# A change to a kernel

A Trainium2 kernel in raw Bass. Each change is traced through the code before it is run; then its result is given, and at the end why.

## The inputs

From the reference program:

~~~python
D_MODEL = 1024
BATCH = 1
SEQ = 1024
DEPTH = 1
PLE_DIM = 256
D_POOL = D_MODEL // 2
POOL_WINDOWS = (2, 4, 8, 16)
N_POOL_GROUPS = len(POOL_WINDOWS)
POOL_GROUP_DIM = D_POOL // N_POOL_GROUPS
SB_HEADS = 8
SB_HEAD_DIM = 64
D_SB = SB_HEADS * SB_HEAD_DIM
Q_BLOCK = 128
D_FF = ((8 * D_MODEL // 3 + 255) // 256) * 256
D_IN = D_POOL + 3 * D_SB + 2 * D_MODEL
RMS_EPS = 1e-6
ML_H = 4
ML_HD = D_MODEL // 8
ML_W = ML_H * ML_HD
ML_CONV = 4
ML_CHUNK = 64
ATT_H = 8
ATT_KV = 2
ATT_HD = 64
ATT_W = ATT_H * ATT_HD
WINDOW = 128
ATT_BLOCK = WINDOW
ROPE_THETA = 10000.0
MIX_W = ML_W + ATT_W
IN_COLS = 4 * ML_W + 2 * ML_H + ATT_W + 2 * ATT_KV * ATT_HD
D_FF_2 = 2816
FFN_CONV = 3
N_MOD = 6
_drawn_inputs = setup_inputs
def setup_inputs(seed=0):
    out = dict(first_inputs(seed))
    for name, value in second_inputs(seed + 1).items():
        if name != "x":
            out[name + "_2"] = value
    return out
def setup_inputs(seed=0):
    import zlib
    import numpy as np
    out = dict(_drawn_inputs(seed))
    spreads = {}
    factors = {'norm_mix': 4.479,
     'pool_scale': 6.354,
     'norm_ffn': 4.471,
     'norm_ple': 200.0,
     'norm_final': 2.759,
     'pre_mix_g_2': 3.991,
     'ml_conv_b_2': 64.0,
     'ml_i_b_2': 200.0,
     'ml_norm_g_2': 24.983,
     'attn_sinks_2': 51.912,
     'attn_norm_g_2': 15.416,
     'post_mix_g_2': 10.343,
     'pre_ffn_g_2': 2.919,
     'ffn_conv_b_2': 7.697,
     'post_ffn_g_2': 11.192}
    for name, (base, spread) in spreads.items():
        noise = np.random.default_rng([zlib.crc32(name.encode()), seed]).standard_normal(out[name].shape)
        drawn = base * np.exp(spread * noise) if base else spread * noise
        out[name] = __import__('jax').numpy.asarray(drawn.astype(out[name].dtype))
    for name, factor in factors.items():
        out[name] = (out[name] * factor).astype(out[name].dtype)
    return out
~~~

## The kernel

This version passes the check below. Parts that the changes do not touch are left out, as marked.

~~~python
from contextlib import ExitStack
import numpy as np
import concourse.bass as bass
from concourse import mybir
F32 = mybir.dt.float32
F32R = mybir.dt.float32r
BF16 = mybir.dt.bfloat16
ACT = mybir.ActivationFunctionType
ALU = mybir.AluOpType
AX = mybir.AxisListType
P = 128
T = 1024
D = 1024
KD = D // P
NB = T // P
HALF = 512
NH = T // HALF
# ... lines 18 to 22 left out
SB_DIM = 64
D_FF = 2816
KF = D_FF // P
PLE = 256
ML_H, ML_D = 4, 128
ML_CONV = 4
AT_H, AT_KV, AT_DIM = 8, 2, 64
FFN_CONV = 3
FFN_GROUP = 2
EXACT_FROM = 16.0
VEC = {}
def _columns():
    at = 0
# ... lines 36 to 51 left out
def constants():
# ... lines 53 to 61 left out
    k2 = np.arange(2 * P)[None, :]
    put("band_neg", np.where((k2 > p) & (k2 <= p + P), 0.0, NEG).astype(np.float32))
    put("later_neg", np.where(p > j, NEG, 0.0).astype(np.float32))
    half = AT_DIM // 2
# ... lines 66 to 78 left out
class Queue:
    def __init__(self, sem):
        self.sem, self.count, self.steps, self.passed = sem, 0, [], {}
    def wait(self, *tokens):
        for t in tokens:
            if t is None:
                continue
            if isinstance(t, list):
                self.wait(*t)
            elif self.passed.get(id(t[0]), 0) < t[1]:
                self.passed[id(t[0])] = t[1]
                self.steps.append(("wait", t[0], t[1]))
    def do(self, step, *tokens):
        self.wait(*tokens)
        self.steps.append(("do", step, None))
    def mark(self, step, *tokens):
        self.wait(*tokens)
        self.count += 1
        self.steps.append(("do", step, (self.sem, 1)))
        return (self.sem, self.count)
    def now(self):
        return (self.sem, self.count) if self.count else None
    def play(self, engine):
        for kind, a, b in self.steps:
            if kind == "wait":
                engine.wait_ge(a, b)
            else:
                made = a(engine)
                if b is not None:
                    made.then_inc(b[0], b[1])
class Buf:
    def __init__(self, ap, busy=None):
        self.ap, self.ready, self.busy = ap, [], list(busy or [])
    def written(self, *tokens):
        self.ready, self.busy = list(tokens), []
    def used(self, *tokens):
        self.busy += tokens
class Ring:
    def __init__(self, bufs):
        self.bufs, self.at = bufs, 0
    def take(self):
        b = self.bufs[self.at % len(self.bufs)]
        self.at += 1
        return b
def two_blocks(nc, io, stages=99):
    with ExitStack() as ctx:
        def sb_in(scope, name, shape, dt=F32):
            return scope.enter_context(nc.sbuf_tensor(name, shape, dt))
# ... lines 127 to 131 left out
        act = Queue(sem("s_scalar"))
        dve = Queue(sem("s_vector"))
        pe = Queue(sem("s_tensor"))
        pool = Queue(sem("s_gpsimd"))
        class Dma:
            def __init__(self, name):
                self.sem, self.count = sem(name), 0
            def start(self, queue, out, in_, *tokens):
                queue.wait(*tokens)
# ... lines 141 to 155 left out
        tmp_mem = sb("tmp_mem", [P, 2, T])
        norm_row = Buf(sb("norm_row", [P, T])[:, :])
        h_hi = sb("h_hi", [P, KD, T], F32R)
        h_lo = sb("h_lo", [P, KD, T], F32R)
        psum_mem = ctx.enter_context(nc.psum_tensor("psum_mem", [P, 8, HALF], F32))
        tmps = Ring([Buf(tmp_mem[:, i, :]) for i in range(2)])
        banks = [Buf(psum_mem[:, b, :]) for b in range(8)]
        class Pair:
            def __init__(self, i):
                self.i = i
                self.ap = psum_mem[:, 2 * i:2 * i + 2, :].rearrange("p a b -> p (a b)")
            @property
            def busy(self):
                return banks[2 * self.i].busy + banks[2 * self.i + 1].busy
            def half(self, n):
                return psum_mem[:, 2 * self.i + n, :]
            def written(self, *tokens):
                for b in (2 * self.i, 2 * self.i + 1):
                    banks[b].written(*tokens)
            @property
            def ready(self):
                return banks[2 * self.i].ready
            def used(self, *tokens):
                for b in (2 * self.i, 2 * self.i + 1):
                    banks[b].used(*tokens)
        pairs = Ring([Pair(i) for i in range(4)])
        def const(name, n=P, rows=P):
            return consts[0:rows, CONST[name]:CONST[name] + n]
# ... lines 184 to 187 left out
        def a_act(out, in_, func, *w, bias=0.0, scale=1.0):
            return act.mark(lambda e: e.activation(out, in_, func, bias=bias, scale=scale), *w)
        def a_copy(out, in_, *w):
            return act.mark(lambda e: e.copy(out, in_), *w)
        def v_copy(out, in_, *w):
            return dve.mark(lambda e: e.tensor_copy(out, in_), *w)
        def v_tt(out, a, b, op, *w):
            return dve.mark(lambda e: e.tensor_tensor(out, a, b, op), *w)
        def v_ts(out, a, s1, op0, *w, s2=None, op1=None):
            if op1 is None:
                return dve.mark(lambda e: e.tensor_scalar(out, a, s1, None, op0), *w)
            return dve.mark(lambda e: e.tensor_scalar(out, a, s1, s2, op0, op1), *w)
        def v_stt(out, a, s, b, op0, op1, *w):
            return dve.mark(lambda e: e.scalar_tensor_tensor(out=out, in0=a, scalar=s, in1=b, op0=op0, op1=op1), *w)
        def g_tt(out, a, b, op, *w):
            return pool.mark(lambda e: e.tensor_tensor(out, a, b, op), *w)
        def mm(out, lhsT, rhs, start, stop, *w):
            pe.do(lambda e: e.matmul(out, lhsT, rhs, start=start, stop=stop, skip_group_check=True), *w)
        def mm_mark(out, lhsT, rhs, start, stop, *w):
            return pe.mark(lambda e: e.matmul(out, lhsT, rhs, start=start, stop=stop, skip_group_check=True), *w)
        def transpose(out, in_, *w, rows=P):
            ident = consts[0:rows, CONST["ident"]:CONST["ident"] + rows]
            return pe.mark(lambda e: e.transpose(out, in_, ident), *w)
        def split(hi, lo, src, *w, bias=None):
            if bias is None:
                t_hi = a_copy(hi, src, *w)
                t_lo = v_tt(lo, src, hi.bitcast(F32), ALU.subtract, t_hi)
            else:
                t_hi = a_act(hi, src, ACT.Identity, *w, bias=bias)
                t_lo = v_stt(lo, src, bias, hi.bitcast(F32), ALU.add, ALU.subtract, t_hi)
            return [t_hi, t_lo]
# ... lines 219 to 263 left out
        class Weights:
            def __init__(self):
                self.raw = [Buf(w_raw[:, i, :]) for i in range(2)]
                self.dma = [Dma(f"w_load{i}") for i in range(2)]
                self.hi = [Buf(w_hi[:, i, :]) for i in range(2)]
                self.lo = [Buf(w_lo[:, i, :]) for i in range(2)]
                self.loaded = self.cut = self.taken = 0
            def load(self):
# ... lines 272 to 276 left out
                t = load(self.dma[i], self.raw[i].ap[:, 0:width], units[n][1], self.raw[i].busy)
                self.raw[i].written(t)
            def split(self):
                n, i = self.cut, self.cut % 2
                if n >= len(units):
                    return
                self.load()
                self.cut += 1
                width = units[n][1].shape[-1]
                raw, hi, lo = self.raw[i], self.hi[i], self.lo[i]
                t_hi = a_copy(hi.ap[:, 0:width], raw.ap[:, 0:width], raw.ready, hi.busy)
                t_lo = g_tt(lo.ap[:, 0:width], raw.ap[:, 0:width], hi.ap[:, 0:width].bitcast(F32), ALU.subtract,
                            t_hi, raw.ready, lo.busy)
                raw.used(t_hi, t_lo)
                hi.written(t_hi)
                lo.written(t_lo)
            def take(self, name):
                n, i = self.taken, self.taken % 2
                assert units[n][0] == name, (units[n][0], name)
                self.taken += 1
                while self.cut < self.taken:
                    self.split()
                return self.hi[i], self.lo[i]
            def ahead(self):
                while self.cut < min(self.taken + 1, len(units)):
                    self.split()
        weights = Weights()
        def project_steps(out, unit, blocks, rhs, waits):
            hi, lo = unit
            mark = None
            n = len(blocks)
            for k, b in enumerate(blocks):
                w_h, w_l = hi.ap[:, b * P:(b + 1) * P], lo.ap[:, b * P:(b + 1) * P]
                x_h, x_l, ready = rhs[k]
                for part, (w, x) in enumerate(((w_h, x_h), (w_h, x_l), (w_l, x_h))):
                    for half in range(NH):
                        cols = slice(half * HALF, (half + 1) * HALF)
                        last = k == n - 1 and part == 2
                        args = (out.half(half), w, x[:, cols], k == 0 and part == 0, last,
                                waits, ready, lo.ready if part == 2 else hi.ready)
                        if last and half == NH - 1:
                            mark = mm_mark(*args)
                        else:
                            mm(*args)
                yield
            hi.used(mark)
            lo.used(mark)
            out.written(mark)
        def one(name, rhs, blocks=tuple(range(KD)), unit=None):
            out = pairs.take()
            if unit is None:
                unit = weights.take(name)
                weights.ahead()
            for _ in project_steps(out, unit, blocks, rhs, out.busy):
                pass
            return out, out.ready[0]
        def two(names, rhs):
            outs, steps = [], []
            for name in names:
                out = pairs.take()
                outs.append(out)
                steps.append(project_steps(out, weights.take(name), tuple(range(KD)), rhs, out.busy))
            for _ in range(KD):
                for st in steps:
                    next(st)
            for st in steps:
                for _ in st:
                    pass
            weights.ahead()
            return [(out, out.ready[0]) for out in outs]
# ... lines 347 to 352 left out
        t_ib = v_copy(ident_bf[:, :], const("ident"), t_const)
        t_cb = v_copy(causal_bf[:, :], const("causal_neg"), t_const)
        t_bb = v_copy(band_bf[:, :], const("band_neg", 2 * P), t_const)
        for q in (pe, act, dve, pool):
            q.wait(t_const, t_vec)
        pe.wait(t_ib, t_cb, t_bb)
        h_busy = [[] for _ in range(KD)]
        h_ready = [[] for _ in range(KD)]
        def h_rhs(ks=range(KD)):
            return [(h_hi[:, k, :], h_lo[:, k, :], h_ready[k]) for k in ks]
        def h_used(mark):
            for k in range(KD):
                h_busy[k].append(mark)
        class SquareSum:
# ... lines 367 to 369 left out
            def add(self, ap, ready, scale=1.0):
                row = self.row
                self.n += 1
                if self.n == 1 and not self.out:
                    self.total = t_sq = a_act(row.ap, ap, ACT.Square, ready, row.busy, scale=scale)
                    return t_sq
                t = tmps.take()
                t_sq = a_act(t.ap, ap, ACT.Square, ready, t.busy, scale=scale)
# ... lines 378 to 382 left out
                else:
                    add = v_tt if self.n >= KD - 1 else g_tt
# ... lines 385 to 387 left out
            def sum_partitions(self, out, ap, start, stop, *w):
                return [mm_mark(out.half(half), const("ones"), ap[:, half * HALF:(half + 1) * HALF], start, stop,
                                out.busy if start else None, *w) for half in range(NH)]
            def inverse(self, eps=EPS, total=None):
                row, total, out, square = self.row, total or self.total, self.out, tmps.take()
# ... lines 393 to 396 left out
                out.written(*total)
                eps_ap = eps_col[:, 0:1] if eps == EPS else eps_col[:, 1:2]
                marks, made = [], []
                for half in range(NH):
                    cols = slice(half * HALF, (half + 1) * HALF)
                    r, v, sq = row.ap[:, cols], out.half(half), square.ap[:, cols]
                    t = a_act(r, v, ACT.Ln, total[half], row.busy,
                              bias=eps_ap, scale=1.0 / D)
                    t_r = a_act(r, r, ACT.Exp, t, scale=-0.5)
                    t = a_act(sq, r, ACT.Square, t_r, square.busy, scale=(0.5 / D) ** 0.5)
                    t = v_stt(sq, v, D * eps, sq, ALU.add, ALU.mult, t)
                    marks.append(t)
                    made.append(dve.mark((lambda r, sq: lambda e: e.scalar_tensor_tensor(
                        out=r, in0=sq, scalar=1.5, in1=r, op0=ALU.subtract, op1=ALU.mult, reverse0=True))(r, sq), t))
                out.used(*marks)
                square.written(*marks)
                square.used(*made)
                row.written(*made)
        eps_col = sb("eps_col", [P, 2])
        t_eps = [dve.mark(lambda e: e.memset(eps_col[:, 0:1], EPS)),
                 dve.mark(lambda e: e.memset(eps_col[:, 1:2], EPS * EPS))]
        act.wait(t_eps)
        def scaled_to_h(k, c, g):
            t_hi = a_act(h_hi[:, k, :], c.ap, ACT.Copy, c.ready, h_busy[k], scale=g)
            t_lo = v_stt(h_lo[:, k, :], c.ap, g, h_hi[:, k, :].bitcast(F32), ALU.mult, ALU.subtract, t_hi,
                         h_busy[k])
            c.used(t_hi, t_lo)
            h_ready[k], h_busy[k] = [t_hi, t_lo], []
        def unscale(out, ps, *w, factor=1.0, rows=slice(0, P)):
            if factor == 1.0:
                t = v_tt(out, ps.ap[rows, :], norm_row.ap[rows, :], ALU.mult, norm_row.ready, *w)
            else:
                t = v_stt(out, ps.ap[rows, :], factor, norm_row.ap[rows, :], ALU.mult, ALU.mult, norm_row.ready, *w)
            norm_row.used(t)
            return t
        def normed_to_h(chunks, row, gains, shifts):
            for k, c in enumerate(chunks):
                t = tmps.take()
                t_h = v_stt(t.ap, c.ap, gains(k), row.ap, ALU.mult, ALU.mult, c.ready, row.ready, t.busy)
                c.used(t_h)
                t.written(t_h)
                made = split(h_hi[:, k, :], h_lo[:, k, :], t.ap, t_h, h_busy[k], bias=shifts(k))
                t.used(*made)
                h_ready[k], h_busy[k] = made, []
        def load_x(scope, name, source, busy):
            mem = sb_in(scope, name, [P, KD, T])
            chunks = []
            for k in range(KD):
                c = Buf(mem[:, k, :])
                c.written(load(dma_x[k], c.ap, source[k], busy))
                chunks.append(c)
            return chunks
        def finish(chunks):
            for k, c in enumerate(chunks):
                t = out_dma.start(sync, io["out"][k], c.ap, c.ready)
            sync.wait(t)
        weights.split()
        weights.split()
        scope = ExitStack()
        x = load_x(scope, "x_first", io["x"], None)
        total = SquareSum(norm_row)
        for k, c in enumerate(x):
            scaled_to_h(k, c, vec("norm_mix", k))
            c.used(total.add(c.ap, c.ready))
        first_qk = two(("w_qkv", "w_qkv"), h_rhs())
        total.inverse()
        scope.close()
        outer = ExitStack()
        yb_hi = sb_in(outer, "yb_hi", [P, 4, T], F32R)
        yb_lo = sb_in(outer, "yb_lo", [P, 4, T], F32R)
        attn = ExitStack()
        free = fence()
# ... lines 469 to 637 stand in the diff
        ya_hi = sb_in(outer, "ya_hi", [P, 4, T], F32R)
        ya_lo = sb_in(outer, "ya_lo", [P, 4, T], F32R)
        pool_scope = ExitStack()
        PAD = 16
        u_mem = [sb_in(pool_scope, f"u_mem{i}", [P, PAD + T]) for i in range(3)]
        pl_hi = [Buf(sb_in(pool_scope, f"pl_hi{i}", [P, T], F32R)[:, :]) for i in range(2)]
        pl_lo = [Buf(sb_in(pool_scope, f"pl_lo{i}", [P, T], F32R)[:, :]) for i in range(2)]
        t_zero = [dve.mark((lambda o: lambda e: e.memset(o, 0.0))(u[:, 0:PAD])) for u in u_mem]
        u_busy = []
        ya_ready = []
        def map_group(g):
            hi, lo = pl_hi[g % 2], pl_lo[g % 2]
            ps, mark = one("w_pool", [(hi.ap, lo.ap, [hi.ready, lo.ready])], (0,))
            hi.used(mark)
            lo.used(mark)
            s = tmps.take()
            t = v_ts(s.ap, ps.ap, vec("pool_scale", g), ALU.mult, mark, s.busy)
            ps.used(t)
            s.written(t)
            made = split(ya_hi[:, g, :], ya_lo[:, g, :], s.ap, t)
            s.used(*made)
            ya_ready.append(made)
        for g, window in enumerate(WINDOWS):
            ps, mark = one("w_u", h_rhs())
            h_used(mark)
            u, a, b = u_mem
            t = unscale(u[:, PAD:], ps, mark, u_busy)
            ps.used(t)
            src, width = u, 1
            dst = a
            t = v_tt(dst[:, PAD:], src[:, PAD:], src[:, PAD - 1:PAD - 1 + T], ALU.add, t, t_zero)
            width = 2
            while width < window:
                src, dst = dst, (b if dst is a else a)
                t = v_tt(dst[:, PAD:], src[:, PAD:], src[:, PAD - width:PAD - width + T], ALU.add, t)
                width *= 2
            s = tmps.take()
            t1 = v_ts(s.ap, dst[:, PAD:], 1.0 / window, ALU.mult, t, s.busy)
            t1 = v_tt(s.ap[:, 0:window], dst[:, PAD:PAD + window],
                      consts[:, CONST["inv_count"] + 16 * g:CONST["inv_count"] + 16 * g + window], ALU.mult, t1)
            t1 = v_tt(s.ap, s.ap, u[:, PAD:], ALU.subtract, t1)
            s.written(t1)
            hi, lo = pl_hi[g % 2], pl_lo[g % 2]
            made = split(hi.ap, lo.ap, s.ap, t1, hi.busy, lo.busy)
            s.used(*made)
            hi.written(made[0])
            lo.written(made[1])
            u_busy = made
            if g > 0:
                map_group(g - 1)
        merged_ready = []
        def merged_to_h(k):
            t_hi = a_copy(h_hi[:, k, :], merged[:, k, :], merged_ready[k], h_busy[k])
            sub = g_tt if k % 3 == 2 else v_tt
            t_lo = sub(h_lo[:, k, :], merged[:, k, :], h_hi[:, k, :].bitcast(F32), ALU.subtract, t_hi, h_busy[k],
                       merged_ready[k])
            h_ready[k], h_busy[k] = [t_hi, t_lo], []
        rhs_b = [(yb_hi[:, k, :], yb_lo[:, k, :], yb_split[k]) for k in range(4)]
        for m in range(KD):
            products = [one("w_ga", h_rhs()), one("w_gb", h_rhs())]
            h_used(products[1][1])
            if m == 0:
                map_group(3)
                pool_scope.close()
                free = fence()
                dve.wait(free)
                merged = sb_in(outer, "merged", [P, KD, T])
            gates = []
            for ps, mark in products:
                g = tmps.take()
                t = unscale(g.ap, ps, mark, g.busy)
                ps.used(t)
                t = a_act(g.ap, g.ap, ACT.Sigmoid, t)
# ... lines 711 to 717 left out
            ps, mark = one("w_ba", rhs_a, tuple(range(4)))
# ... lines 719 to 721 left out
            ps, mark = one("w_bb", rhs_b, tuple(range(4)))
            t2 = v_tt(g_b.ap, g_b.ap, ps.ap, ALU.mult, mark, g_b.ready)
            ps.used(t2)
            t3 = v_tt(merged[:, m, :], merged[:, m, :], g_b.ap, ALU.add, t, t2)
            g_b.used(t3)
            merged_ready.append(t3)
# ... lines 728 to 732 left out
        total = SquareSum(norm_row)
        for m in range(KD):
            ps, mark = one("w_out", h_rhs())
            h_used(mark)
# ... lines 737 to 746 left out
        def feed_forward(names, activate, add, start):
            with ExitStack() as s:
# ... lines 749 to 751 left out
                act.wait(free)
                dve.wait(free)
                ready = [[None] * FFN_GROUP for _ in range(2)]
                busy = [[], []]
                for g in range(n_groups + 1):
                    if g < n_groups:
                        side = g % 2
                        for i in range(FFN_GROUP):
                            t = activate(g * FFN_GROUP + i, start if g + i == 0 else None)
                            made = split(hid_hi[side][:, i, :], hid_lo[side][:, i, :], t.ap, t.ready, busy[side])
                            t.used(*made)
                            ready[side][i] = made
                    if g > 0:
                        side = (g - 1) % 2
                        rhs = [(hid_hi[side][:, i, :], hid_lo[side][:, i, :], ready[side][i])
                               for i in range(FFN_GROUP)]
                        for half in range(2):
                            unit = weights.take("w_down")
                            weights.ahead()
                            for mi in range(4):
                                m = 4 * half + mi
                                ps, mark = one("w_down", rhs, tuple(mi * FFN_GROUP + i for i in range(FFN_GROUP)), unit)
                                add(g - 1, m, ps, mark)
                        busy[side] = [mark]
        def gated_chunk(i, start):
            if start:
                (ps, mark), (ps2, mark2) = two(("w_gate", "w_up"), h_rhs())
                start()
            else:
                ps, mark = one("w_gate", h_rhs())
            h_used(mark)
            s = tmps.take()
            t = unscale(s.ap, ps, mark, s.busy)
            ps.used(t)
            t = a_act(s.ap, s.ap, ACT.Silu, t)
            t = v_tt(s.ap, s.ap, norm_row.ap, ALU.mult, norm_row.ready, t)
            norm_row.used(t)
            if not start:
                ps2, mark2 = one("w_up", h_rhs())
            h_used(mark2)
# ... lines 792 to 808 left out
        def cut_p(k):
            t = tmps.take()
            t_in = p_dma.start(sync, t.ap, io["p"][k], free, t.busy)
            made = split(p_hi[:, k, :], p_lo[:, k, :], t.ap, t_in)
            t.written(t_in)
            t.used(*made)
            rhs_p.append((p_hi[:, k, :], p_lo[:, k, :], made))
        ada = ExitStack()
        ada_raw = Ring([Buf(sb_in(ada, f"ada_raw{i}", [P, 1024])[:, :], free) for i in range(2)])
# ... lines 818 to 820 left out
        t_c = a_act(c_silu[:, :], vec("c", 0, KD), ACT.Silu, free)
        mod_ready = []
        def modulation_steps():
            for part in range(6):
                for k in range(KD):
                    n = part * KD + k
                    raw = ada_raw.take()
                    t = ada_dma[n % 2].start(sync, raw.ap, io["w_ada"][part, k], raw.busy)
                    raw.written(t)
                    if k == 0:
                        t = v_ts(ada_sum.ap, raw.ap, c_silu[:, 0:1], ALU.mult, t, t_c, ada_sum.busy)
                    else:
                        t = v_stt(ada_sum.ap, raw.ap, c_silu[:, k:k + 1], ada_sum.ap, ALU.mult, ALU.add, t,
                                  ada_sum.ready)
                    raw.used(t)
                    ada_sum.written(t)
                    yield
                out = pairs.take()
                for j in range(KD):
                    mark = mm_mark(out.ap[:, j:j + 1], ada_sum.ap[:, j * P:(j + 1) * P], const("ones", 1), True, True,
# ... lines 841 to 856 left out
        def park(chunks, ks=range(KD)):
            done = []
# ... lines 859 to 867 left out
        for _ in modulation:
# ... lines 869 to 875 left out
        act.wait(t, mod_ready)
        dve.wait(t)
# ... lines 878 to 882 left out
        dve.wait(free)
        act.wait(free)
        pool.wait(free)
# ... lines 886 to 889 left out
        for m in range(KD):
            if m % 4 == 0:
                unit = weights.take("w_pp")
# ... lines 893 to 908 left out
            t2 = v_tt(x[m].ap, x[m].ap, s.ap, ALU.add, t, x[m].ready, x[m].busy)
# ... lines 910 to 920 left out
        plain_row.busy = [t]
# ... lines 922 to 929 left out
        for q in (act, dve, pool):
            q.wait(free)
# ... lines 932 to 940 left out
        at = ExitStack()
# ... lines 942 to 953 left out
        def rotate(s, ps, mark):
            raw = rope_in.take()
# ... lines 956 to 959 left out
            for half in range(NH):
                cols = slice(half * HALF, (half + 1) * HALF)
# ... lines 962 to 970 left out
            else:
                t = v_tt(w.ap, raw.ap, w.ap, ALU.add, t_s, t_c)
                for g in range(AT_KV):
                    for par in range(2):
                        pad = k_pad[g][par]
                        t1 = v_copy(pad.ap[head_rows(par), :], w.ap[head_rows(g), :], t)
# ... lines 977 to 999 left out
        ps, mark = one("w_v_at", h_rhs())
        h_used(mark)
        rotate(4, *previous)
        for _ in turn_steps(ps, mark, pairs.take(), lambda ap, m: v_at.written(
                a_copy(v_at.ap.rearrange("p (b d) -> p b d", b=NB), ap, m)) or v_at.ready[0]):
            pass
        turn.close()
        def value_and_gate_steps():
            for s in range(8, 17):
                unit = weights.take("w_ml" if s < 16 else "w_gates")
# ... lines 1010 to 1026 left out
        filler = value_and_gate_steps()
        at_scale = AT_DIM ** -0.5
        free = fence()
        for q in (act, dve):
            q.wait(free)
# ... lines 1032 to 1042 left out
        def attend_scores(n, g):
            first = P if n == 0 else 0
# ... lines 1045 to 1048 left out
            ts = []
            for hh in range(HG):
                h = g * HG + hh
                bank, off = banks[hh // 2], (hh % 2) * 2 * P
                pad = k_pad[g][h % 2]
# ... lines 1054 to 1161 left out
        for _ in filler:
# ... lines 1163 to 1165 left out
        for q in (act, dve, pool):
            q.wait(free)
# ... lines 1168 to 1184 left out
        def gate_steps():
# ... lines 1186 to 1201 left out
            I, NF, B, G, CM, M, W, X = (g_mem[:, i, :] for i in range(8))
# ... lines 1203 to 1259 left out
        for _ in gating:
# ... lines 1261 to 1272 left out
        for q in (act, dve, pool):
            q.wait(free)
# ... lines 1275 to 1415 left out
        parts = chunk_scores(0, d[0])
# ... lines 1417 to 1444 left out
        for q in (act, dve, pool):
            q.wait(free)
# ... lines 1447 to 1483 left out
        act.wait(free)
        dve.wait(free)
# ... lines 1486 to 1528 left out
        done = []
        normed_sum(y, x, total,
                   lambda k: done.append(out_dma.start(sync, io["out"][k], x[k].ap, x[k].ready)))
        sync.wait(done[-1])
# ... lines 1533 to 1552 left out
def stripes(w, first=0, last=None, k=KD, m=1):
# ... lines 1554 to 1585 left out
    def put(name, value, rows=P):
# ... lines 1587 to 1618 left out
~~~

## The check

Each version is built for the chip and then run in the instruction-level simulator with its race detector on. The run must end, and the outputs must be finite and agree with the reference within bounds. A version can fail by a data race, a semaphore race, a deadlock, NaN or inf, wrong values, a read of memory that it has not written, or a refusal by the build. The simulator fills memory that was never written with NaN and refuses most reads of bytes that still belong to an earlier tile.

## Change 1, to the kernel above

~~~diff
--- before.py
+++ after.py
@@ -469,169 +469,258 @@
         act.wait(free)
         dve.wait(free)
         pool.wait(free)
-        pads = [[Buf(sb_in(attn, f"q_pad{i}{par}", [P, T])[:, :]) for par in range(2)] for i in range(2)]
-        k_feat = [Buf(sb_in(attn, f"k_feat{i}", [P, T])[:, :]) for i in range(2)]
-        v_tok = [Buf(sb_in(attn, f"v_tok{i}", [P, T])[:, :]) for i in range(2)]
-        pad_zero = []
-        for side in pads:
-            for par in range(2):
-                other = slice(64, 128) if par == 0 else slice(0, 64)
-                pad_zero.append(dve.mark((lambda o: lambda e: e.memset(o, 0.0))(side[par].ap[other, :])))
-        pe.wait(pad_zero)
-        proj_pair = Pair(3)
+        def halves(mem):
+            return [Buf(mem[:, i * HALF:(i + 1) * HALF]) for i in range(NH)]
+        q_both = [halves(sb_in(attn, f"q_both{par}", [P, T], F32R)) for par in range(2)]
+        k_twice = [halves(sb_in(attn, f"k_twice{par}", [P, T], F32R)) for par in range(2)]
+        k_low = halves(sb_in(attn, "k_low", [P, T], F32R))
+        v_parts = [sb_in(attn, f"v_parts{i}", [P, NB, 2, P], F32R) for i in range(2)]
+        v_ready, v_busy = [[], []], [[], []]
+        q_raw, k_raw = (halves(tmp_mem[:, i, :]) for i in range(2))
+        v_raw = Buf(sb_in(attn, "v_raw", [P, HALF])[:, :])
+        z_banks, proj_bank, o_banks, c_banks = Ring(banks[0:3]), banks[3], banks[4:6], banks[6:8]
         def head_rows(par):
             return slice(64 * par, 64 * par + 64)
-        def take_q(j, ps, mark):
-            done = []
+        def norm_half(half):
+            return norm_row.ap[:, half * HALF:(half + 1) * HALF]
+        def take_raw(dst, src, half, factor, mark):
+            d = dst[half]
+            t = v_stt(d.ap, src.ap, factor, norm_half(half), ALU.mult, ALU.mult, mark, d.busy, norm_row.ready)
+            norm_row.used(t)
+            src.used(t)
+            d.written(t)
+        def cut_q(half):
+            raw = q_raw[half]
             for par in range(2):
-                rows, pad = head_rows(par), pads[j % 2][par]
-                t = unscale(pad.ap[rows, :], ps, mark, pad.busy, factor=SB_DIM ** -0.5, rows=rows)
-                pad.written(t)
-                done.append(t)
-            ps.used(*done)
-        def take_k(j, ps, mark):
-            k = k_feat[j % 2]
-            t = unscale(k.ap, ps, mark, k.busy)
-            ps.used(t)
-            k.written(t)
-        def take_v(j, ps, mark):
-            v_t, v = tmps.take(), v_tok[j % 2]
-            t = unscale(v_t.ap, ps, mark, v_t.busy)
-            ps.used(t)
-            v_t.written(t)
+                rows, other, b = head_rows(par), head_rows(1 - par), q_both[par][half]
+                t_hi = a_copy(b.ap[rows, :], raw.ap[rows, :], raw.ready, b.busy)
+                t_lo = v_tt(b.ap[other, :], raw.ap[rows, :], b.ap[rows, :].bitcast(F32), ALU.subtract, t_hi)
+                b.written(t_hi, t_lo)
+                raw.used(t_hi, t_lo)
+        def cut_k(half):
+            raw, low = k_raw[half], k_low[half]
+            lows = []
+            for par in range(2):
+                rows, other, b = head_rows(par), head_rows(1 - par), k_twice[par][half]
+                t_hi = a_copy(b.ap[rows, :], raw.ap[rows, :], raw.ready, b.busy)
+                t_2 = a_copy(b.ap[other, :], raw.ap[rows, :])
+                lows.append(v_tt(low.ap[rows, :], raw.ap[rows, :], b.ap[rows, :].bitcast(F32), ALU.subtract, t_hi,
+                                 low.busy))
+                b.written(t_hi, t_2)
+                raw.used(t_2, lows[-1])
+            low.written(*lows)
+        def take_v(j, src, half, mark, turned):
+            t = v_tt(v_raw.ap, src.ap, norm_half(half), ALU.mult, mark, v_raw.busy, norm_row.ready)
+            norm_row.used(t)
+            src.used(t)
+            v_raw.written(t)
             yield
-            for b in range(NB):
-                mark = transpose(ps.ap[:, b * P:(b + 1) * P], v_t.ap[:, b * P:(b + 1) * P], t, ps.busy)
-            v_t.used(mark)
-            ps.written(mark)
-            t = a_copy(v.ap, ps.ap, mark, v.busy)
-            ps.used(t)
-            v.written(t)
+            for b in range(4):
+                mark = transpose(turned.ap[:, b * P:(b + 1) * P], v_raw.ap[:, b * P:(b + 1) * P], t, turned.busy)
+            v_raw.used(mark)
+            turned.written(mark)
+            side = j % 2
+            keys = turned.ap.rearrange("p (b h d) -> p b h d", b=4, h=2)
+            for par in range(2):
+                out = v_parts[side][:, 4 * half:4 * half + 4, par, :]
+                hi, lo = out[:, :, head_rows(par)], out[:, :, head_rows(1 - par)]
+                t_hi = a_copy(hi, keys[:, :, par, :], mark, v_busy[side])
+                t_lo = v_tt(lo, keys[:, :, par, :], hi.bitcast(F32), ALU.subtract, t_hi)
+                turned.used(t_hi, t_lo)
+                v_ready[side] += [t_hi, t_lo]
         def qkv_steps(j):
             for part in range(3):
                 unit = weights.take("w_qkv")
                 weights.ahead()
-                yield from project_steps(proj_pair, unit, tuple(range(KD)), h_rhs(), proj_pair.busy)
-                mark = proj_pair.ready
-                h_used(mark[0])
-                if part == 0:
-                    take_q(j, proj_pair, mark)
-                elif part == 1:
-                    take_k(j, proj_pair, mark)
-                else:
-                    yield from take_v(j, proj_pair, mark)
-        e_ring = Ring([Buf(sb_in(attn, f"e_tile{i}", [P, HALF])[:, :]) for i in range(3)])
-        sp_ring = Ring([Buf(sb_in(attn, f"sp_tile{i}", [P, HALF])[:, :]) for i in range(3)])
-        a_ring = Ring([Buf(sb_in(attn, f"a_tile{i}", [P, HALF])[:, :]) for i in range(3)])
-        acc = [[Buf(sb_in(attn, f"acc{par}{i}", [P, HALF])[:, :]) for i in range(2)] for par in range(2)]
-        zbanks = Ring([banks[i] for i in range(4)])
+                hi, lo = unit
+                for half in range(NH):
+                    cols = slice(half * HALF, (half + 1) * HALF)
+                    busy = proj_bank.busy
+                    for k in range(KD):
+                        w_h, w_l = hi.ap[:, k * P:(k + 1) * P], lo.ap[:, k * P:(k + 1) * P]
+                        x_h, x_l = h_hi[:, k, cols], h_lo[:, k, cols]
+                        mm(proj_bank.ap, w_h, x_h, k == 0, False, busy, h_ready[k], hi.ready)
+                        mm(proj_bank.ap, w_h, x_l, False, False)
+                        mark = mm_mark(proj_bank.ap, w_l, x_h, False, k == KD - 1, lo.ready)
+                        yield
+                    proj_bank.written(mark)
+                    if part == 0:
+                        take_raw(q_raw, proj_bank, half, SB_DIM ** -0.5, mark)
+                    elif part == 1:
+                        take_raw(k_raw, proj_bank, half, 1.0, mark)
+                    else:
+                        if half == 0:
+                            v_ready[j % 2] = []
+                        yield from take_v(j, proj_bank, half, mark, proj_bank)
+                hi.used(mark)
+                lo.used(mark)
+                h_used(mark)
+        def tile_ring(name, n, dt=F32):
+            return Ring([Buf(sb_in(attn, f"{name}{i}", [P, HALF], dt)[:, :]) for i in range(n)])
+        sp_ring = tile_ring("softplus", 3)
+        sp_hi_ring, sp_lo_ring = tile_ring("softplus_hi", 2, F32R), tile_ring("softplus_lo", 2, F32R)
+        a_ring = tile_ring("weight", 2)
+        a_hi_ring, a_lo_ring = tile_ring("weight_hi", 2, F32R), tile_ring("weight_lo", 2, F32R)
+        minus_tri = sb_in(attn, "minus_tri_r", [P, P], F32R)
+        minus_ones = sb_in(attn, "minus_ones_r", [P, P], F32R)
+        pe.wait(v_copy(minus_tri[:, :], const("minus_tri")), v_copy(minus_ones[:, :], const("minus_ones")))
         yb_split = [[] for _ in range(4)]
         act.do(lambda e: e.preload_act_table_set("natural_log_exp_and_others"))
         def score(tile):
             j, par, g, kb, c0, n = tile["at"]
-            z = tile["z"] = zbanks.take()
-            pad, k = pads[j % 2][par], k_feat[j % 2]
-            mark = mm_mark(z.ap[:, 0:n], k.ap[:, kb * P:(kb + 1) * P],
-                           pad.ap[:, g * HALF + c0:(g + 1) * HALF], True, not tile["diag"],
-                           z.busy, pad.ready, k.ready)
+            z = tile["z"] = z_banks.take()
+            rows, keys = head_rows(par), slice((kb % 4) * P, (kb % 4 + 1) * P)
+            q, k2, kl = q_both[par][g], k_twice[par][kb // 4], k_low[kb // 4]
+            mm(z.ap[:, 0:n], k2.ap[:, keys], q.ap[:, c0:HALF], True, False, z.busy, q.ready, k2.ready)
+            mark = mm_mark(z.ap[:, 0:n], kl.ap[rows, keys], q.ap[rows, c0:HALF], False, not tile["diag"], kl.ready)
             if tile["diag"]:
                 mark = mm_mark(z.ap[:, 0:P], ident_bf[:, :], causal_bf[:, :], False, True)
-            pad.used(mark)
-            k.used(mark)
+            for b in (q, k2, kl):
+                b.used(mark)
             z.written(mark)
         def softplus(tile):
             n, z = tile["at"][5], tile["z"]
-            e_t, sp_t = e_ring.take(), sp_ring.take()
-            tile["sp"] = sp_t
-            t1 = v_ts(e_t.ap[:, 0:n], z.ap[:, 0:n], EXACT_FROM, ALU.min, z.ready, e_t.busy)
-            t2 = a_act(e_t.ap[:, 0:n], e_t.ap[:, 0:n], ACT.Exp, t1)
-            t3 = a_act(e_t.ap[:, 0:n], e_t.ap[:, 0:n], ACT.Ln, t2, bias=1.0)
-            tile["ln"] = (e_t, t3)
+            sp = tile["sp"] = sp_ring.take()
+            t = v_ts(sp.ap[:, 0:n], z.ap[:, 0:n], EXACT_FROM, ALU.min, z.ready, sp.busy)
+            t = a_act(sp.ap[:, 0:n], sp.ap[:, 0:n], ACT.Exp, t)
+            sp.written(a_act(sp.ap[:, 0:n], sp.ap[:, 0:n], ACT.Ln, t, bias=1.0))
         def softplus_end(tile):
-            n, z, sp_t = tile["at"][5], tile["z"], tile["sp"]
-            e_t, t3 = tile["ln"]
-            t4 = v_tt(sp_t.ap[:, 0:n], e_t.ap[:, 0:n], z.ap[:, 0:n], ALU.max, t3, sp_t.busy)
-            e_t.written(t3)
-            e_t.used(t4)
-            sp_t.written(t4)
-            z.ready = [t4]
+            n, z, sp = tile["at"][5], tile["z"], tile["sp"]
+            hi, lo = tile["parts"] = sp_hi_ring.take(), sp_lo_ring.take()
+            t = v_tt(sp.ap[:, 0:n], sp.ap[:, 0:n], z.ap[:, 0:n], ALU.max, sp.ready)
+            z.ready = [t]
+            t_hi = a_copy(hi.ap[:, 0:n], sp.ap[:, 0:n], t, hi.busy)
+            t_lo = g_tt(lo.ap[:, 0:n], sp.ap[:, 0:n], hi.ap[:, 0:n].bitcast(F32), ALU.subtract, t, t_hi, lo.busy)
+            sp.written(t)
+            sp.used(t_hi, t_lo)
+            hi.written(t_hi)
+            lo.written(t_lo)
         def sums(tile):
+            n, z = tile["at"][5], tile["z"]
+            hi, lo = tile["parts"]
+            mm(z.ap[:, 0:n], minus_tri[:, :], hi.ap[:, 0:n], False, False, hi.ready, z.ready)
+            mark = mm_mark(z.ap[:, 0:n], minus_tri[:, :], lo.ap[:, 0:n], False, True, lo.ready)
+            hi.used(mark)
+            lo.used(mark)
+            z.written(mark)
+        def carry(tile):
             j, par, g, kb, c0, n = tile["at"]
-            z, sp_t = tile["z"], tile["sp"]
-            old, new = acc[par]
-            first = kb == 4 * g + 3
-            wide = P if tile["diag"] else 0
-            mark = mm_mark(z.ap[:, 0:n], const("minus_tri"), sp_t.ap[:, 0:n], False, first, sp_t.ready, z.ready)
-            if not first:
-                mark = mm_mark(z.ap[:, wide:n], const("minus_ones"), old.ap[:, c0 + wide:HALF], False, True, old.ready)
-                old.used(mark)
-            sp_t.used(mark)
-            z.written(mark)
-            if kb > 0:
-                tokens = []
-                if wide:
-                    tokens.append(pool.mark(
-                        lambda e: e.tensor_copy(new.ap[:, c0:c0 + P], sp_t.ap[:, 0:P]), sp_t.ready, new.busy))
-                if not first:
-                    tokens.append(g_tt(new.ap[:, c0 + wide:HALF], old.ap[:, c0 + wide:HALF], sp_t.ap[:, wide:n],
-                                       ALU.add, sp_t.ready, old.ready, new.busy))
-                    old.used(tokens[-1])
-                sp_t.used(*tokens)
-                new.written(*tokens)
-                acc[par] = [new, old]
+            (hi, lo), c = tile["parts"], c_banks[par]
+            if kb == 0:
+                return
+            new = P if tile["diag"] else 0
+            if new:
+                mark = mm_mark(c.ap[:, c0:c0 + P], minus_ones[:, :], hi.ap[:, 0:P], True, False, c.busy)
+            if n > new:
+                mark = mm_mark(c.ap[:, c0 + new:HALF], minus_ones[:, :], hi.ap[:, new:n], False, False, c.busy)
+            mark = mm_mark(c.ap[:, c0:HALF], minus_ones[:, :], lo.ap[:, 0:n], False, True)
+            hi.used(mark)
+            lo.used(mark)
+            c.written(mark)
         def weigh(tile):
-            n, z = tile["at"][5], tile["z"]
-            a_t = tile["a"] = a_ring.take()
-            t = a_act(a_t.ap[:, 0:n], z.ap[:, 0:n], ACT.Exp, z.ready, a_t.busy)
-            z.used(t)
-            a_t.written(t)
+            j, par, g, kb, c0, n = tile["at"]
+            z, c = tile["z"], c_banks[par]
+            a = tile["a"] = a_ring.take()
+            new = P if tile["diag"] else 0
+            if n > new:
+                t = (v_copy if par else a_copy)(a.ap[:, new:n], c.ap[:, c0 + new:HALF], c.ready, a.busy)
+                c.used(t)
+                t = v_tt(a.ap[:, new:n], a.ap[:, new:n], z.ap[:, new:n], ALU.add, t, z.ready)
+                z.used(t)
+                t = a_act(a.ap[:, new:n], a.ap[:, new:n], ACT.Exp, t)
+            if new:
+                t = a_act(a.ap[:, 0:P], z.ap[:, 0:P], ACT.Exp, z.ready, a.busy)
+                z.used(t)
+            a.written(t)
+        def cut_weight(tile):
+            j, par, g, kb, c0, n = tile["at"]
+            a = tile["a"]
+            hi, lo = tile["a_parts"] = a_hi_ring.take(), a_lo_ring.take()
+            t_hi = v_copy(hi.ap[:, 0:n], a.ap[:, 0:n], a.ready, hi.busy)
+            t_lo = g_tt(lo.ap[:, 0:n], a.ap[:, 0:n], hi.ap[:, 0:n].bitcast(F32), ALU.subtract, t_hi, a.ready, lo.busy)
+            a.used(t_hi, t_lo)
+            hi.written(t_hi)
+            lo.written(t_lo)
         def mix(tile):
             j, par, g, kb, c0, n = tile["at"]
-            a_t, o, v = tile["a"], banks[4 + par], v_tok[j % 2]
-            mark = mm_mark(o.ap[:, c0:HALF], v.ap[:, kb * P:(kb + 1) * P], a_t.ap[:, 0:n],
-                           kb == 4 * g + 3, kb == 0, a_t.ready, v.ready, o.busy if kb == 4 * g + 3 else None)
-            a_t.used(mark)
-            v.used(mark)
+            (hi, lo), o, side = tile["a_parts"], o_banks[par], j % 2
+            v = v_parts[side][:, kb, par, :]
+            first, new = kb == 4 * g + 3, P if tile["diag"] else 0
+            if new:
+                mm(o.ap[:, c0:c0 + P], v, hi.ap[:, 0:P], True, False, hi.ready, v_ready[side], o.busy if first else None)
+            if n > new:
+                mm(o.ap[:, c0 + new:HALF], v, hi.ap[:, new:n], False, False, hi.ready, v_ready[side])
+            mark = mm_mark(o.ap[:, c0:HALF], v, lo.ap[:, 0:n], False, kb == 0, lo.ready)
+            hi.used(mark)
+            lo.used(mark)
+            v_busy[side] = [mark]
             if kb == 0:
                 o.written(mark)
                 rows, cols = head_rows(par), slice(g * HALF, (g + 1) * HALF)
-                made = split(yb_hi[rows, j, cols], yb_lo[rows, j, cols], o.ap[rows, :], mark)
-                o.used(*made)
+                y = sp_ring.take()
+                t = a_copy(y.ap[rows, :], o.ap[head_rows(1 - par), :], mark, y.busy)
+                t = v_tt(y.ap[rows, :], y.ap[rows, :], o.ap[rows, :], ALU.add, t)
+                o.used(t)
+                y.written(t)
+                made = split(yb_hi[rows, j, cols], yb_lo[rows, j, cols], y.ap[rows, :], t)
+                y.used(*made)
                 yb_split[j] += made
         tiles = []
         for j in range(4):
-            for g in range(NH):
+            for g in reversed(range(NH)):
                 for kb in range(4 * g + 3, -1, -1):
                     for par in range(2):
                         c0 = max(0, kb - 4 * g) * P
                         tiles.append({"at": (j, par, g, kb, c0, HALF - c0), "diag": kb >= 4 * g})
+        per_pair = len(tiles) // 4
         (ps_q, mark_q), (ps_k, mark_k) = first_qk
         h_used(mark_k)
-        ps, mark = one("w_qkv", h_rhs())
-        h_used(mark)
-        take_q(0, ps_q, mark_q)
-        take_k(0, ps_k, mark_k)
-        for _ in take_v(0, ps, mark):
-            pass
+        ps_v, mark_v = one("w_qkv", h_rhs())
+        h_used(mark_v)
+        def bank_of(pair, half):
+            return banks[2 * pair.i + half]
+        for half in (1, 0):
+            take_raw(q_raw, bank_of(ps_q, half), half, SB_DIM ** -0.5, mark_q)
+            take_raw(k_raw, bank_of(ps_k, half), half, 1.0, mark_k)
+            cut_q(half)
+            cut_k(half)
+        for half in (1, 0):
+            for _ in take_v(0, bank_of(ps_v, half), half, mark_v, banks[6 + half]):
+                pass
         filler = iter(())
-        for i in range(len(tiles) + 4):
+        for i in range(len(tiles) + 5):
+            j, step = divmod(i, per_pair)
             if i < len(tiles):
-                if i % (len(tiles) // 4) == 0:
+                if step == 0:
                     for _ in filler:
                         pass
-                    j = tiles[i]["at"][0]
                     filler = qkv_steps(j + 1) if j < 3 else iter(())
                 score(tiles[i])
                 softplus(tiles[i])
                 next(filler, None)
+            if 0 <= i - 3 < len(tiles):
+                carry(tiles[i - 3])
+                cut_weight(tiles[i - 3])
             if 0 <= i - 1 < len(tiles):
                 softplus_end(tiles[i - 1])
             if 0 <= i - 2 < len(tiles):
                 sums(tiles[i - 2])
                 weigh(tiles[i - 2])
-            if 0 <= i - 4 < len(tiles):
-                mix(tiles[i - 4])
+            if 0 <= i - 5 < len(tiles):
+                mix(tiles[i - 5])
+            next(filler, None)
+            if j < 3 and step == 18:
+                cut_q(1)
+            if j < 3 and step == 19:
+                cut_k(1)
+            if 0 < j < 4 and step == 1:
+                cut_k(0)
+            if 0 < j < 4 and step == 2:
+                cut_q(0)
         attn.close()
+        proj_pair = Pair(3)
+        for b, t_ in zip(tmps.bufs, (0, 1)):
+            b.busy = []
         free = fence()
         for q in (act, dve, pool):
             q.wait(free)
~~~

### Trace

1. The diff, hunk by hunk.
   - Attention buffers: `pads`, `k_feat`, `v_tok`, `e_ring` and `acc` go. `q_both`, `k_twice`, `k_low`, `v_parts`, `v_raw` and F32R hi/lo rings come in. `q_raw` and `k_raw` alias `tmp_mem`.
   - PSUM: z uses banks 0-2, projection bank 3, outputs banks 4-5, and new carry accumulators `c_banks` banks 6-7.
   - `take_raw`, `cut_q`, `cut_k`, `take_v`, `qkv_steps`: work by half, with fp32r splits.
   - `score`, `softplus`, `softplus_end`, `sums`: fp32r products, and the carry leaves `sums`.
   - `carry`, `weigh`, `cut_weight`, `mix`: the running key sum accumulates in PSUM, and the output takes hi and lo products.
   - Tile order has g reversed. The schedule grows to `len(tiles) + 5` with cuts at fixed steps. `proj_pair` and the `tmps` busy lists are reset at the end.

2. Space. Per partition, removed: 16 + 8 + 8 + 6 + 6 + 6 + 8 = 58 KiB. Added: 8 + 8 + 4 + 16 + 2 + 6 + 8 + 4 + 8 + 1 = 65 KiB. Growth is 7 KiB. The allocations of the constants and other buffers are left out, so no total can be formed.

3. Aliased `tmp_mem`. Are earlier accesses closed? `free = fence()` is waited on by act, dve and pool before the first `take_raw`, and no `tmps.take()` occurs in the attention loop.

4. Bank handover. `first_qk` takes pairs 0 and 1 and V takes pair 2, so V sits in banks 4-5. `src.used(t)` records the DVE reads on banks 0-5. The first V turn goes to banks 6 and 7, and `turned.used(t_hi, t_lo)` is later met by `c.busy`. `o.busy if first` covers banks 4-5.

5. Schedule. Each j has 24 tiles: g=1 fills steps 0-15 and g=0 steps 16-23. The filler advances twice per step, with 16 yields per Q or K part.
   - Raw Q is complete at the 17th `next` (step 8), and raw K at the 33rd (step 16). `cut_q(1)` at step 18 and `cut_k(1)` at 19 follow both, and g=1 is fully scored by then.
   - V needs more `next` calls than remain, but `for _ in filler` drains it at the next step 0.
   - `cut_k(0)` at step 1 and `cut_q(0)` at step 2 precede the next overwrite of `q_raw`, about step 4, and the g=0 scores at step 16.
   - `v_ready[j % 2] = []` comes past step 16, while the old side's last mix is at step 4.

6. Ring reuse. z has three banks: `score(i)` takes tile i-3's bank, whose `weigh` was issued at i-1 and recorded by `z.used(t)`. The extra `y = sp_ring.take()` at step i takes tile i-2's slot, whose `softplus_end` was at i-1, and it waits on `y.busy`. These hold.

7. Algebra of the split. `q_both` holds hi in its own rows and lo in the others, while `k_twice` repeats hi, so one K=128 product gives hi·hi + hi·lo. `k_low` over 64 rows gives lo·hi. `v_parts` similarly puts the lo product in the other output rows, and `y` adds them. The 64-row operands start at 0 or 64, both at matching partitions.

8. Carry timing. `weigh(t)` runs at t+2. The preceding tile of the same par is t-2, whose `carry` runs at t+1. `carry(t)` at t+3 waits on `c.busy`, which holds the reads of `weigh(t)`. Order is sound.

9. Carry contents. The line is `mark = mm_mark(c.ap[:, c0:c0 + P], minus_ones[:, :], hi.ap[:, 0:P], True, False, c.busy)`, issued for every diagonal tile with `kb > 0`. What does its start do to the rest of the bank? Run g=1, par 0.
   - kb=7: c0=384, n=128. Start on columns 384-511, then lo accumulates there.
   - kb=6: c0=256, n=256. Start on columns 256-383. The Trainium skill's PSUM page states that a first matmul clears the written bits of the whole 2 KiB bank on the quadrants written, not only its own columns. All 128 output partitions are written, so the bits of columns 384-511 are cleared too.
   - The following `mm_mark(c.ap[:, c0 + new:HALF], ..., False, False, c.busy)` on 384-511 finds clear bits and overwrites. The sum of kb=7 is lost.
   - kb=5 and kb=4 repeat this. After kb=4 only kb=4's softplus sums remain in columns 128-511.

10. Does the simulator really clear bank-wide? The removed `mix` started only at `kb == 4 * g + 3`, on columns 384-511, and reached columns 256-383 later with start False. Bank 4 had just held V projections in all 512 columns, so their bits were set. With a clear limited to the written columns, that passing version would have added stale V values. It therefore relied on the bank-wide clear.

11. `mix` has the same form: `mm(o.ap[:, c0:c0 + P], v, hi.ap[:, 0:P], True, False, ...)` on every diagonal tile. At kb=6 the start clears bank 4 or 5, and the product into `c0 + new:HALF` overwrites kb=7's output for columns 384-511. kb=5 and kb=4 overwrite again. For g=1, kb 3-0 then accumulate properly onto only kb=4's part. For g=0, the older columns are lost in the same way at kb=2 and 1, and also at kb=0, itself diagonal. The nearest keys' contributions vanish for most queries.

12. Do these become NaN? `c` and `o` are written with finite products before each read; overwriting leaves finite data. Every row's z minus its own tile's sum stays at most about 0, and a partial negative carry does not raise it, so the exponentials stay finite.

13. Other engine meetings. In `take_v`, par 1's ACT `a_copy` of `keys` waits for `mark` and `v_busy`, and nothing makes it wait for par 0's DVE `v_tt` on the same `turned` bank. Both only read. The skill says that read against read in one bank and quadrant also collides on the chip. Whether the detector flags two reads is not shown, so this is a possible earlier failure. In `weigh`, the ACT and DVE reads are chained through `t`.

14. Weighing. The bank-wide clear in `carry` and `mix` occurs on every schedule, and drops whole key blocks from both the log-weights and the outputs, far beyond rounding. The read-read overlap in `take_v` depends on what the detector checks and ranks second; space cannot be totalled. The run should end finite and disagree with the reference.

Verdict before the run: it gives wrong values (chance of passing: 5 in 100).

### Result

The version failed with a data race.

~~~text
PsumBankConflict: PSUM bank conflict (core 0): DVE READ(psum_mem) and the earlier Activation READ(psum_mem) both use PSUM bank 7, partitions 0-31, and nothing orders them: the earlier instruction is Activation instruction #40 and engine DVE is only synchronized with Activation instructions through #39.
Prior Instruction I-1133 : ACT TensorCopy out=[dt.float32r@v_parts0_set+1216:[[2048, 128], [256, 4], [1, 64]]] in=[dt.float32@psum_mem_set+3648:[[4096, 128], [128, 4], [1, 64]]]  update:S[s_scalar]++1
Current Instruction I-4332 : DVE TensorTensor wait:S[s_scalar]>=39 out=[dt.float32r@v_parts0_set+1088:[[2048, 128], [256, 4], [1, 64]]] in=[dt.float32@psum_mem_set+3584:[[4096, 128], [128, 4], [1, 64]], dt.float32@v_parts0_set+1024:[[2048, 128], [256, 4], [1, 64]]] op=AluOpType.subtract  update:S[s_vector]++1
~~~

## Trying a fix

Step 13 found it. DVE's bank 7 read at 3584 is par 0's `t_lo`, waiting for scalar 39; Activation #40, at 3648, is par 1's `t_hi`. That copy must wait for par 0's `t_lo`. Steps 9 and 11 and one ring order are mended too.

~~~diff
--- before.py
+++ after.py
@@ -522,8 +522,9 @@
             side = j % 2
             keys = turned.ap.rearrange("p (b h d) -> p b h d", b=4, h=2)
+            t_lo = None
             for par in range(2):
                 out = v_parts[side][:, 4 * half:4 * half + 4, par, :]
                 hi, lo = out[:, :, head_rows(par)], out[:, :, head_rows(1 - par)]
-                t_hi = a_copy(hi, keys[:, :, par, :], mark, v_busy[side])
+                t_hi = a_copy(hi, keys[:, :, par, :], mark, v_busy[side], t_lo)
                 t_lo = v_tt(lo, keys[:, :, par, :], hi.bitcast(F32), ALU.subtract, t_hi)
                 turned.used(t_hi, t_lo)
@@ -611,5 +612,5 @@
             new = P if tile["diag"] else 0
             if new:
-                mark = mm_mark(c.ap[:, c0:c0 + P], minus_ones[:, :], hi.ap[:, 0:P], True, False, c.busy)
+                mark = mm_mark(c.ap[:, c0:c0 + P], minus_ones[:, :], hi.ap[:, 0:P], kb == 4 * g + 3, False, c.busy)
             if n > new:
                 mark = mm_mark(c.ap[:, c0 + new:HALF], minus_ones[:, :], hi.ap[:, new:n], False, False, c.busy)
@@ -648,5 +649,5 @@
             first, new = kb == 4 * g + 3, P if tile["diag"] else 0
             if new:
-                mm(o.ap[:, c0:c0 + P], v, hi.ap[:, 0:P], True, False, hi.ready, v_ready[side], o.busy if first else None)
+                mm(o.ap[:, c0:c0 + P], v, hi.ap[:, 0:P], first, False, hi.ready, v_ready[side], o.busy if first else None)
             if n > new:
                 mm(o.ap[:, c0 + new:HALF], v, hi.ap[:, new:n], False, False, hi.ready, v_ready[side])
@@ -701,5 +702,4 @@
             if 0 <= i - 3 < len(tiles):
                 carry(tiles[i - 3])
-                cut_weight(tiles[i - 3])
             if 0 <= i - 1 < len(tiles):
                 softplus_end(tiles[i - 1])
@@ -709,4 +709,6 @@
             if 0 <= i - 5 < len(tiles):
                 mix(tiles[i - 5])
+            if 0 <= i - 3 < len(tiles):
+                cut_weight(tiles[i - 3])
             next(filler, None)
             if j < 3 and step == 18:
~~~

Par 1's copy now follows par 0's DVE read. `carry` and `mix` start only at `kb == 4 * g + 3`; later new columns find clear bits. `cut_weight(i-3)` took the two-slot `weight_hi` and `weight_lo` buffers of tile i-5 before its `mix`; it now follows. Every wait still names an earlier token, so no deadlock enters, and no space is added. Left-out lines and the first full run of attention remain the risk. Chance of passing: 80 in 100.

The patched version passed the check.

The run confirms that the patched version passes; it was not run on a chip. The wait on `t_lo` cures the fault and gives up the overlap of `par` 1's copy with `par` 0's subtraction. With both copies issued first, the wait could sit on the DVE side instead. The edits to `carry`, `mix` and the place of `cut_weight` were not tested alone, so the run does not prove each of them.

## Why change 1 failed

The rule is in the message and in the Trainium skill's PSUM page: two engines on one bank and quadrant collide, reads against reads included, and different columns do not help. By that page a chip is harmed when the reads overlap in time: an error is raised and the readers mostly get wrong data. Before the change, one `a_copy` was the only read of the transposed bank, so no second engine met it.

The trace in hindsight. Step 13 found the exact pair: the `par` 1 `a_copy` of `keys` against the `par` 0 `v_tt`. It also cited read against read as a collision, then called it only "possible" because the detector's treatment of two reads was "not shown". The check runs with a race detector on, and the missing wait is visible in `t_hi = a_copy(hi, keys[:, :, par, :], mark, v_busy[side])`. Step 14 therefore ranked wrongly: the pair is unordered on every schedule, and the first `take_v` comes before any `carry` or `mix`.

The fault of steps 9 and 11, a start on diagonal tiles after the first clearing the bank's bits, follows from the PSUM page but was not run in isolation. The patched version does not have it: it starts only at `kb == 4 * g + 3`.

Step 6 checked the z banks and `sp_ring`, but not `a_hi_ring` and `a_lo_ring`. With two slots each, `cut_weight(tiles[i - 3])` came before `mix(tiles[i - 5])` and took its buffers. The `mix` would then wait for the newer tile's tokens and read its weights: by the code wrong values, though no run showed it alone. Step 6's slot for `y` is right only for `par` 0. The second `y = sp_ring.take()`, one step later, takes tile i-1's slot, whose `softplus_end` stands earlier in the same step, so that reuse is still ordered.

Step 4's "V takes pair 2", and with it step 10's V projections in bank 4, is not pinned by the printed lines, because `inverse` uses an `out` whose origin is not printed. The finding does not depend on it.

To carry over. Any two accesses by different engines to one PSUM bank and quadrant, two reads included, need an order, by a direct wait or through a chain of waits; disjoint columns and read-only access do not give one. In a loop, check each access against the other engine's accesses in the neighbouring trips as well as in its own.
